# Mixer schedule: order of the branch-B projections within the branch-A heads, and the tick budgets that go with them

A Trainium2 kernel in Tile, reviewed for correctness before it was run.

## The reference

~~~python
import math
import jax, jax.numpy as jnp
from jax import lax
import numpy as np
D_MODEL = 1024
BATCH = 1
SEQ = 512
DEPTH = 2
HEAD_DIM = 64
Q_BLOCK = 128
SCALE = HEAD_DIM ** -0.5
A_HEADS = 4
B_HEADS = 6
C_HEADS = 6
D_PAIRS = ((128, 1), (512, 4), (2048, 16))
D_GROUPS = len(D_PAIRS)
D_HEADS_PER_GROUP = 2
D_HEADS = D_GROUPS * D_HEADS_PER_GROUP
N_BRANCH = 4
FFN_HIDDEN = 2816
REL_BUCKETS = 32
REL_MAX_DIST = 128
REL_HEADS = A_HEADS + D_HEADS
RMS_EPS = 1e-6
NEG_INF = -1e30
IN_SPLITS = (
    A_HEADS * 2 * HEAD_DIM, A_HEADS * 2 * HEAD_DIM, A_HEADS * 2 * HEAD_DIM,
    B_HEADS * HEAD_DIM, B_HEADS * HEAD_DIM, B_HEADS * HEAD_DIM,
    C_HEADS * HEAD_DIM, C_HEADS * HEAD_DIM, C_HEADS * HEAD_DIM, C_HEADS,
    D_HEADS * HEAD_DIM, D_HEADS * HEAD_DIM, D_HEADS * HEAD_DIM,
    N_BRANCH * D_MODEL,
)
D_IN = sum(IN_SPLITS)
BRANCH_WIDTHS = (A_HEADS * 2 * HEAD_DIM, B_HEADS * HEAD_DIM, C_HEADS * HEAD_DIM, D_HEADS_PER_GROUP * HEAD_DIM)
kernel_name = 'hybrid_gated_parallel_mixers'
def _offsets(sizes):
    return [int(v) for v in np.cumsum(sizes)[:-1]]
def rms_norm(x, g):
    xf = x.astype(jnp.float32)
    y = xf * lax.rsqrt(jnp.mean(xf * xf, axis=-1, keepdims=True) + RMS_EPS)
    return (y * g.astype(jnp.float32)).astype(x.dtype)
def swiglu(h, w_i, w_o):
    gate, up = jnp.split(h @ w_i, 2, axis=-1)
    return (jax.nn.silu(gate) * up) @ w_o
def split_heads(t, n):
    b, s, _ = t.shape
    return t.reshape(b, s, n, -1).transpose(0, 2, 1, 3)
def merge_heads(t):
    b, h, s, d = t.shape
    return t.transpose(0, 2, 1, 3).reshape(b, s, h * d)
def rel_bucket(n):
    max_exact = REL_BUCKETS // 2
    nf = jnp.maximum(n, 1).astype(jnp.float32)
    large = max_exact + (jnp.log(nf / max_exact) / math.log(REL_MAX_DIST / max_exact)
                         * (REL_BUCKETS - max_exact)).astype(jnp.int32)
    large = jnp.minimum(large, REL_BUCKETS - 1)
    return jnp.where(n < max_exact, n, large)
def causal_rel_bias(table, q0, kv_len):
    n = (q0 + jnp.arange(Q_BLOCK))[:, None] - jnp.arange(kv_len)[None, :]
    return jnp.moveaxis(table[rel_bucket(jnp.maximum(n, 0))], -1, 0).astype(jnp.float32)
def causal_mask(q0, kv_len, strict):
    t = (q0 + jnp.arange(Q_BLOCK))[:, None]
    s = jnp.arange(kv_len)[None, :]
    return s < t if strict else s <= t
def sweep_blocks(block_fn, seq):
    return jnp.concatenate([block_fn(i * Q_BLOCK, (i + 1) * Q_BLOCK) for i in range(seq // Q_BLOCK)], axis=2)
def diff_attention(q, k, v, q_gain, k_gain, lam_vecs, subln_gain, rel_table, lam_init):
    b, s, _ = q.shape
    q = rms_norm(q.reshape(b, s, A_HEADS, 2, HEAD_DIM), q_gain).transpose(0, 3, 2, 1, 4)
    k = rms_norm(k.reshape(b, s, A_HEADS, 2, HEAD_DIM), k_gain).transpose(0, 3, 2, 1, 4)
    v = split_heads(v, A_HEADS)
    lv = lam_vecs.astype(jnp.float32)
    lam = jnp.exp(jnp.sum(lv[0] * lv[1])) - jnp.exp(jnp.sum(lv[2] * lv[3])) + lam_init
    def block(q0, kv_len):
        sc = jnp.einsum('bmhqd,bmhkd->bmhqk', q[:, :, :, q0:q0 + Q_BLOCK], k[:, :, :, :kv_len],
                        preferred_element_type=jnp.float32) * SCALE + causal_rel_bias(rel_table, q0, kv_len)
        p = jax.nn.softmax(jnp.where(causal_mask(q0, kv_len, False), sc, NEG_INF), axis=-1)
        w = p[:, 0] - lam * p[:, 1]
        return jnp.einsum('bhqk,bhkd->bhqd', w.astype(v.dtype), v[:, :, :kv_len])
    o = sweep_blocks(block, s)
    o = rms_norm(o, subln_gain) * (1.0 - lam_init)
    return merge_heads(o)
def stick_breaking_attention(q, k, v):
    b, s, _ = q.shape
    q, k, v = split_heads(q, B_HEADS), split_heads(k, B_HEADS), split_heads(v, B_HEADS)
    def block(q0, kv_len):
        z = jnp.einsum('bhqd,bhkd->bhqk', q[:, :, q0:q0 + Q_BLOCK], k[:, :, :kv_len],
                       preferred_element_type=jnp.float32) * SCALE
        mask = causal_mask(q0, kv_len, True)
        u = jnp.where(mask, jax.nn.log_sigmoid(-z), 0.0)
        tail = lax.cumsum(u, axis=3, reverse=True) - u
        a = jnp.where(mask, jnp.exp(jax.nn.log_sigmoid(z) + tail), 0.0)
        return jnp.einsum('bhqk,bhkd->bhqd', a.astype(v.dtype), v[:, :, :kv_len])
    return merge_heads(sweep_blocks(block, s))
def forgetting_attention(q, k, v, f_logit, f_bias, q_gain, k_gain):
    b, s, _ = q.shape
    q = rms_norm(q.reshape(b, s, C_HEADS, HEAD_DIM), q_gain).transpose(0, 2, 1, 3)
    k = rms_norm(k.reshape(b, s, C_HEADS, HEAD_DIM), k_gain).transpose(0, 2, 1, 3)
    v = split_heads(v, C_HEADS)
    log_f = jax.nn.log_sigmoid((f_logit + f_bias).astype(jnp.float32))
    cum = jnp.cumsum(log_f, axis=1).transpose(0, 2, 1)
    def block(q0, kv_len):
        sc = jnp.einsum('bhqd,bhkd->bhqk', q[:, :, q0:q0 + Q_BLOCK], k[:, :, :kv_len],
                        preferred_element_type=jnp.float32) * SCALE
        sc = sc + cum[:, :, q0:q0 + Q_BLOCK, None] - cum[:, :, None, :kv_len]
        p = jax.nn.softmax(jnp.where(causal_mask(q0, kv_len, False), sc, NEG_INF), axis=-1)
        return jnp.einsum('bhqk,bhkd->bhqd', p.astype(v.dtype), v[:, :, :kv_len])
    return merge_heads(sweep_blocks(block, s))
def dilated_attention(q, k, v, q_gain, k_gain, rel_table):
    b, s, _ = q.shape
    shape5 = (b, s, D_GROUPS, D_HEADS_PER_GROUP, HEAD_DIM)
    q = rms_norm(q.reshape(shape5), q_gain)
    k = rms_norm(k.reshape(shape5), k_gain)
    v = v.reshape(shape5)
    outs, lses = [], []
    for g, (window, dilation) in enumerate(D_PAIRS):
        dist = dilation * jnp.arange(window // dilation + 1)
        bias = rel_table[rel_bucket(dist)][:, g * D_HEADS_PER_GROUP:(g + 1) * D_HEADS_PER_GROUP]
        bias = bias.T.astype(jnp.float32)
        qg, kg, vg = q[:, :, g], k[:, :, g], v[:, :, g]
        def block(q0):
            pos = q0 + jnp.arange(Q_BLOCK)[:, None] - dist[None, :]
            valid = pos >= 0
            idx = jnp.maximum(pos, 0)
            kb = jnp.take(kg, idx, axis=1)
            vb = jnp.take(vg, idx, axis=1)
            qb = lax.dynamic_slice_in_dim(qg, q0, Q_BLOCK, axis=1)
            sc = jnp.einsum('bqhd,bqkhd->bhqk', qb, kb, preferred_element_type=jnp.float32) * SCALE
            sc = jnp.where(valid, sc + bias[None, :, None, :], NEG_INF)
            m = jnp.max(sc, axis=-1, keepdims=True)
            e = jnp.exp(sc - m)
            l = jnp.sum(e, axis=-1, keepdims=True)
            o = jnp.einsum('bhqk,bqkhd->bqhd', (e / l).astype(vg.dtype), vb)
            lse = (m + jnp.log(l))[..., 0].transpose(0, 2, 1)
            return o, lse
        o, lse = lax.map(block, jnp.arange(s // Q_BLOCK) * Q_BLOCK)
        outs.append(o.transpose(1, 0, 2, 3, 4).reshape(b, s, D_HEADS_PER_GROUP, HEAD_DIM))
        lses.append(lse.transpose(1, 0, 2, 3).reshape(b, s, D_HEADS_PER_GROUP))
    alpha = jax.nn.softmax(jnp.stack(lses), axis=0)
    o = jnp.sum(alpha[..., None] * jnp.stack(outs).astype(jnp.float32), axis=0)
    return o.reshape(b, s, -1).astype(v.dtype)
def setup_inputs(seed: int = 0) -> dict:
    key = jax.random.key(seed)
    ks = iter(jax.random.split(key, 32))
    L, D = DEPTH, D_MODEL
    def nrm(shape, scale):
        return jax.random.normal(next(ks), shape, jnp.float32) * scale
    def gain(shape):
        return 1.0 + nrm(shape, 0.02)
    return {
        'x': nrm((BATCH, SEQ, D), 1.0),
        'rel_table': nrm((REL_BUCKETS, REL_HEADS), 0.2),
        'ffn1_norm': gain((L, D)),
        'ffn1_w_in': nrm((L, D, 2 * FFN_HIDDEN), D ** -0.5),
        'ffn1_w_out': nrm((L, FFN_HIDDEN, D), FFN_HIDDEN ** -0.5),
        'mix_norm': gain((L, D)),
        'w_in': nrm((L, D, D_IN), D ** -0.5),
        'gate_bias': nrm((L, N_BRANCH * D), 0.02),
        'forget_bias': 2.0 + nrm((L, C_HEADS), 0.1),
        'a_q_norm': gain((L, HEAD_DIM)),
        'a_k_norm': gain((L, HEAD_DIM)),
        'a_lambda': nrm((L, 4, HEAD_DIM), 0.1),
        'a_subln': gain((L, 2 * HEAD_DIM)),
        'c_q_norm': gain((L, HEAD_DIM)),
        'c_k_norm': gain((L, HEAD_DIM)),
        'd_q_norm': gain((L, HEAD_DIM)),
        'd_k_norm': gain((L, HEAD_DIM)),
        'w_branch': jnp.concatenate([nrm((L, w, D), w ** -0.5) for w in BRANCH_WIDTHS], axis=1),
        'w_out': nrm((L, D, D), D ** -0.5),
        'ffn2_norm': gain((L, D)),
        'ffn2_w_in': nrm((L, D, 2 * FFN_HIDDEN), D ** -0.5),
        'ffn2_w_out': nrm((L, FFN_HIDDEN, D), FFN_HIDDEN ** -0.5),
    }
def reference(x, rel_table, ffn1_norm, ffn1_w_in, ffn1_w_out, mix_norm, w_in, gate_bias, forget_bias,
              a_q_norm, a_k_norm, a_lambda, a_subln, c_q_norm, c_k_norm, d_q_norm, d_k_norm,
              w_branch, w_out, ffn2_norm, ffn2_w_in, ffn2_w_out):
    b, s, _ = x.shape
    in_idx = _offsets(IN_SPLITS)
    br_idx = _offsets(BRANCH_WIDTHS)
    for l in range(DEPTH):
        x = x + 0.5 * swiglu(rms_norm(x, ffn1_norm[l]), ffn1_w_in[l], ffn1_w_out[l])
        h = rms_norm(x, mix_norm[l])
        (aq, ak, av, bq, bk, bv, cq, ck, cv, cf, dq, dk, dv, gl) = jnp.split(h @ w_in[l], in_idx, axis=-1)
        lam_init = 0.8 - 0.6 * math.exp(-0.3 * l)
        oa = diff_attention(aq, ak, av, a_q_norm[l], a_k_norm[l], a_lambda[l], a_subln[l],
                            rel_table[:, :A_HEADS], lam_init)
        ob = stick_breaking_attention(bq, bk, bv)
        oc = forgetting_attention(cq, ck, cv, cf, forget_bias[l], c_q_norm[l], c_k_norm[l])
        od = dilated_attention(dq, dk, dv, d_q_norm[l], d_k_norm[l], rel_table[:, A_HEADS:])
        wa, wb, wc, wd = jnp.split(w_branch[l], br_idx, axis=0)
        gates = jax.nn.sigmoid(gl + gate_bias[l]).reshape(b, s, N_BRANCH, D_MODEL)
        merged = (gates[:, :, 0] * (oa @ wa) + gates[:, :, 1] * (ob @ wb)
                  + gates[:, :, 2] * (oc @ wc) + gates[:, :, 3] * (od @ wd))
        x = x + merged @ w_out[l]
        x = x + 0.5 * swiglu(rms_norm(x, ffn2_norm[l]), ffn2_w_in[l], ffn2_w_out[l])
    return x
_drawn_inputs = setup_inputs
def setup_inputs(seed=0):
    import zlib
    import numpy as np
    out = dict(_drawn_inputs(seed))
    spreads = {}
    factors = {'ffn1_norm': 4.053,
     'gate_bias': 8.0,
     'forget_bias': 32.288,
     'a_q_norm': 5.078,
     'a_k_norm': 4.835,
     'a_subln': 16.699,
     'c_q_norm': 8.0,
     'c_k_norm': 8.0,
     'd_q_norm': 8.0,
     'd_k_norm': 8.0,
     'ffn2_norm': 5.795}
    for name, (base, spread) in spreads.items():
        noise = np.random.default_rng([zlib.crc32(name.encode()), seed]).standard_normal(out[name].shape)
        drawn = base * np.exp(spread * noise) if base else spread * noise
        out[name] = __import__('jax').numpy.asarray(drawn.astype(out[name].dtype))
    for name, factor in factors.items():
        out[name] = (out[name] * factor).astype(out[name].dtype)
    return out
~~~

## The kernel before

This version deadlocked:

~~~text
DeadlockException: Deadlock detected!
Tile pl0B002_5122 (needed by I-5124, InstMemset from kernel.py::434) is waiting for a slot of tag 'pl' of pool 'mx0' (bufs=2); all of that tag's slots are held by pl0B000_4902, pl0B010_4953.
Tile v0B2_4495 (needed by I-4504, InstActivation from kernel.py::318) is waiting for a slot of tag 'v' of pool 'mx0' (bufs=4); all of that tag's slots are held by v0B0_4493, v0B1_4494, v0a2_3759, v0a3_4131.
Tile pqB000_4573 (needed by I-4580, InstMatmult from kernel.py::176) is waiting for a slot of tag 'mm' of pool 'psm' (bufs=4); all of that tag's slots are held by pt0bv0_4192, pt0bv1_4193, pt0bv2_4194, pt0bv3_4195.
Tile hibqk01_0_4876 (needed by I-4878, InstActivation from kernel.py::114) is waiting for a slot of tag 'hi' of pool 'wp' (bufs=4); all of that tag's slots are held by hibqk00_0_4576, hibqk00_4_4645, hibqk03_0_4708, hibqk03_4_4761.
Tile rawbqk04_4_4966 (needed by I-4967, InstDMACopy from kernel.py::110) is waiting for a slot of tag 'raw' of pool 'wp' (bufs=3); all of that tag's slots are held by rawbqk01_0_4874, rawbqk01_4_4892, rawbqk04_0_4940.
If the tiles on a line above must be live at the same time, raise bufs= for their tag or give some of them another tag.
  line 874, in kernel: with tile.TileContext(nc) as tc:
~~~

Parts that the change does not touch are left out, as marked.

~~~python
import math
from contextlib import ExitStack
import numpy as np
import concourse.bass as bass
import concourse.tile as tile
from concourse import mybir
from concourse._compat import with_exitstack
from concourse.masks import make_identity
F32 = mybir.dt.float32
F32R = mybir.dt.float32r
BF16 = mybir.dt.bfloat16
AF = mybir.ActivationFunctionType
ALU = mybir.AluOpType
AX = mybir.AxisListType
PSUM = bass.MemoryType.PSUM
DRAM = bass.MemoryType.DRAM
P = 128
D = 1024
S = 512
L = 2
HID = 2816
NK = D // P
NH = HID // P
NT = S // P
EPS = 1e-6
HP = 3000
LAG1 = 1
LAG2 = 1
NEG = -1e30
AH = 4
CW = 512
OFF = dict(aq=0, ak=512, av=1024, bq=1536, bk=1920, bv=2304, cq=2688, ck=3072, cv=3456,
           dq=3846, dk=4230, dv=4614, gl=4998)
BR_ROW = (0, 512, 896, 1280)
BR_K = (4, 3, 3, 1)
TOK_N = dict(a0=384, a1=384, a2=384, a3=384, bv=384, c0=390, c1=384, c2=384, d0=384, d1=384, d2=384)
UNITS = 2
D_PAIRS = ((128, 1), (512, 4), (2048, 16))
PV = dict(n1=0, nm=8, n2=16, gb=24, aq=56, ak=57, cq=58, ck=59, dq=60, dk=61, sub=62)
NPV = 63
D_W = (256, 128, 128)
D_L = (384, 256, 256)
A_L = 640
# ... lines 44 to 48 left out
def _one_hot(length, dist, valid):
    o = np.zeros((33, length), np.float32)
    for u in range(length):
        if valid[u]:
            o[int(_bucket(dist[u])), u] = 1.0
        else:
            o[32, u] = NEG
    return o
# ... lines 57 to 72 left out
def trunk_kernel(ctx: ExitStack, tc: tile.TileContext, a, out):
    nc = tc.nc
    cst = ctx.enter_context(tc.tile_pool(name="cst", bufs=1))
    per = ctx.enter_context(tc.tile_pool(name="per", bufs=1))
    wp = ctx.enter_context(tc.tile_pool(name="wp", bufs=4))
    drm = ctx.enter_context(tc.tile_pool(name="drm", bufs=1, space=DRAM))
    psm = ctx.enter_context(tc.tile_pool(name="psm", bufs=4, space=PSUM))
    psa = ctx.enter_context(tc.tile_pool(name="psa", bufs=2, space=PSUM))
    V = nc.vector
    A = nc.scalar
    T = nc.tensor
    ident = cst.tile([P, P], F32, name="ident")
    make_identity(nc, ident)
    ones = cst.tile([P, P], F32, name="ones")
    V.memset(ones, 1.0)
    epsc = cst.tile([P, 1], F32, name="epsc")
    V.memset(epsc, EPS)
    onec = cst.tile([P, 1], F32, name="onec")
    V.memset(onec, 1.0)
    zeroc = cst.tile([P, 1], F32, name="zeroc")
    V.memset(zeroc, 0.0)
    identb = cst.tile([P, P], BF16, name="identb")
    V.tensor_copy(identb, ident)
    maskb = cst.tile([P, 2, P], BF16, name="maskb")
    sel = cst.tile([2, P], F32, name="sel")
    pv = cst.tile([P, L, NPV], F32, name="pv")
    fb = cst.tile([P, L, 6], F32, name="fb")
    lamc = cst.tile([P, L], F32, name="lamc")
    skew = {}
    def mm_tile(name):
        return psm.tile([P, S], F32, tag="mm", name=name)
    def s_tile(name):
        return psa.tile([P, S], F32, tag="s", name=name)
    def t_tile(name):
        return psa.tile([P, S], F32, tag="t", name=name)
    def load_split(src, n, name):
        raw = wp.tile([P, CW], F32, tag="raw", name=f"raw{name}", bufs=3)
        nc.sync.dma_start(raw[:, :n], src)
        hi = wp.tile([P, CW], F32R, tag="hi", name=f"hi{name}")
        lo = wp.tile([P, CW], F32R, tag="lo", name=f"lo{name}")
# ... lines 113 to 116 left out
    def rsq_small(ss, n, inv, pool, name):
        v = pool.tile([P, 16], F32, tag="rv", name=f"rv{name}", bufs=2)
        y = pool.tile([P, 16], F32, tag="ry", name=f"ry{name}", bufs=3)
        t = pool.tile([P, 16], F32, tag="rt", name=f"rt{name}", bufs=2)
# ... lines 121 to 128 left out
    class Norm:
        def __init__(self, l, which, name):
            self.l, self.col, self.name = l, PV[which], name
            self.xh, self.xl = [], []
            self.ssq = per.tile([P, S], F32, tag="ssq", name=f"ssq{name}")
        def add(self, m, xt, alloc):
            if m == 0:
                A.activation(self.ssq, xt, AF.Square)
            else:
                sq = alloc(f"sq{self.name}_{m}")
                A.activation(sq, xt, AF.Square)
                V.tensor_tensor(self.ssq, self.ssq, sq, ALU.add)
            g = pv[:, self.l, self.col + m:self.col + m + 1]
            xh = per.tile([P, S], F32R, tag="xh", name=f"xh{self.name}_{m}", bufs=NK)
            xl = per.tile([P, S], F32R, tag="xl", name=f"xl{self.name}_{m}", bufs=NK)
# ... lines 144 to 147 left out
        def finish(self, cols=False):
            ps = s_tile(f"pn{self.name}")
            T.matmul(ps, ones, self.ssq, start=True, stop=True)
            self.rb = per.tile([P, S], F32, tag="rb", name=f"rb{self.name}")
            A.activation(self.rb, ps, AF.Sqrt, bias=epsc, scale=1.0 / D)
            V.reciprocal(self.rb, self.rb)
            if cols:
# ... lines 155 to 159 left out
                self.rc = per.tile([P, 2 * NT], F32, tag="rc", name=f"rc{self.name}")
# ... lines 161 to 168 left out
    def perm_view(x, order):
        return x if order == 0 else x.rearrange("p (j r) -> p r j", r=4)
    def perm_src(x, order):
        return x if order == 0 else x.rearrange("p (r j) -> p r j", r=4)
    def mm3(ps, hi, lo, c, xh, xl, first, last):
        wh = hi[:, c * P:(c + 1) * P]
# ... lines 175 to 190 left out
    def ffn(l, w_in, w_out, x, nrm, nxt, name, final, hook=None):
        with tc.tile_pool(name=f"ff{name}", bufs=2, reuse_waits="tile") as fp:
            fh, fl = [], []
            for j in range(NH):
                if j == 2 and hook is not None:
                    hook()
                pg = mm_tile(f"pg{name}{j}")
# ... lines 198 to 200 left out
                g = fp.tile([P, S], F32, tag="g", name=f"g{name}{j}")
                u = fp.tile([P, S], F32, tag="u", name=f"u{name}{j}")
# ... lines 203 to 206 left out
                h = fp.tile([P, S], F32R, tag="fh", name=f"fh{name}{j}", bufs=NH)
                lo = fp.tile([P, S], F32R, tag="fl", name=f"fl{name}{j}", bufs=NH)
# ... lines 209 to 212 left out
            for m in range(NK):
# ... lines 214 to 218 left out
                else:
                    nxt.add(m, x[m], lambda n: fp.tile([P, S], F32, tag="sq", name=n, bufs=2))
    def setup(l0x):
        with tc.tile_pool(name="setup", bufs=2) as sp:
            nc.gpsimd.dma_start(pv, a["pv"].rearrange("l p c -> p l c"))
            msk = sp.tile([P, 2, P], F32, name="msk")
# ... lines 225 to 231 left out
            lam = sp.tile([P, L, 4, 64], F32, name="lam")
            nc.gpsimd.dma_start(lam, a["a_lambda"].partition_broadcast(P))
            lp = sp.tile([P, L, 2, 64], F32, name="lp")
            V.tensor_tensor(lp, lam[:, :, 0::2, :], lam[:, :, 1::2, :], ALU.mult)
            ls = sp.tile([P, L, 2], F32, name="ls")
# ... lines 237 to 244 left out
    def setup_bias():
        with tc.tile_pool(name="setupb", bufs=2) as sp:
            tab = sp.tile([33, 10], F32, name="tab")
            V.memset(tab, 1.0)
            nc.gpsimd.dma_start(tab[0:32, :], a["rel_table"])
            ohl = A_L + sum(D_L)
            oh = sp.tile([33, ohl], F32, name="oh", bufs=1)
            nc.gpsimd.dma_start(oh, a["oh"])
# ... lines 253 to 258 left out
            for i, (h, o, ln, w, key) in enumerate(jobs):
                st = sp.tile([33, P], F32, tag="st", name=f"st{i}")
                V.tensor_copy(st, tab[:, h:h + 1].to_broadcast([33, P]))
                row = sp.tile([P, A_L], F32, tag="row", name=f"row{i}")
# ... lines 263 to 267 left out
                scr = drm.tile([P, ln], F32, name=f"scr{i}")
                nc.gpsimd.dma_start(scr, row[:, :ln])
                base = scr[:, :]
                skew[key] = bass.AP(tensor=base.tensor, offset=base.offset + 127, ap=[[ln - 1, P], [1, w]])
    def mixer(l, x, nrm, nxt, xs):
        with tc.tile_pool(name=f"mx{l}", bufs=1, reuse_waits="tile") as mp:
            def sb_tile(name):
                return mp.tile([P, S], F32, tag="sb", name=name, bufs=6)
            def st_tile(name, dt=F32R):
                return mp.tile([P, S], dt, tag="st", name=name, bufs=10)
            def bias_tile(name, srcs):
                t = mp.tile([P, S], F32, tag="bias", name=f"bias{l}{name}", bufs=4)
# ... lines 280 to 297 left out
            def evac_qk(ps, grp, order):
                res = []
                for t in range(NT):
                    v = mp.tile([P, 256], F32, tag="q1", name=f"q1{l}{grp}{t}", bufs=8)
# ... lines 302 to 305 left out
            def evac_v32(ps, grp, order):
                v = mp.tile([P, NT, P], F32, tag="v", name=f"v{l}{grp}", bufs=4)
# ... lines 308 to 319 left out
            def v_tile(name):
                return mp.tile([P, NT, 256], F32R, tag="v", name=f"v{l}{name}", bufs=4)
            def head_norm(tiles, name):
                nh = 4
                n = nh * NT
                ss = mp.tile([P, n], F32, tag="ss", name=f"ss{l}{name}", bufs=2)
# ... lines 326 to 339 left out
            def hi_of(dst, src, r0, gain):
                if gain is None:
                    A.activation(dst, src[r0:r0 + 64], AF.Copy)
                else:
                    A.activation(dst, src[r0:r0 + 64], AF.Copy, scale=gain[r0:r0 + 64])
            def lo_of(dst, src, r0, gain, h):
                h = h.bitcast(F32)
                if gain is None:
                    V.tensor_tensor(dst, src[r0:r0 + 64], h, ALU.subtract)
                else:
                    V.scalar_tensor_tensor(dst, src[r0:r0 + 64], gain[r0:r0 + 64], h, ALU.mult, ALU.subtract)
            def stack_q(src, gain, name):
# ... lines 352 to 367 left out
            def scores(qs, ks, hh, i, name, mask=None):
# ... lines 369 to 372 left out
                T.matmul(ps[:, :n], qs[hh][:, b], ks[hh][:, :n], start=True, stop=False)
                T.matmul(ps[:, :n], qs[hh][r0:r0 + 64, b], ks[2][r0:r0 + 64, :n], start=False, stop=mask is None)
                if mask is not None:
                    T.matmul(ps[:, b], identb, mask, start=False, stop=True)
                return ps[:, :(i + 1) * P]
            def proj_norm(key, grp, order, mix, extra=()):
                ps = []
                yield from proj_tok(grp, order, ps)
                tl = evac_qk(ps, grp, order)
                if mix == "c":
# ... lines 383 to 385 left out
                    if grp == "c0":
                        forget(ps)
                else:
                    v = evac_v32(ps, grp, order)
                head_norm(tl, grp)
# ... lines 391 to 393 left out
                def feat(j):
                    g = (gq, gk)[j]
                    pt = feat_psum(tl, j * P, f"{grp}{j}")
                    if mix == "d":
                        res[j] = st_tile(f"D{l}{grp}{j}", F32)
                        V.tensor_scalar(res[j], pt, g, None, ALU.mult)
                    else:
                        res[j] = (stack_q, stack_k)[j](pt, g, grp)
                    if j == 1:
                        ready[key] = tuple(res)
                at(1, lambda: feat(0))
                at(2, lambda: feat(1))
            def softmax_row(ps, bias, w, lsum, mx, name):
                e = sb_tile(f"e{l}{name}")
                V.tensor_tensor_reduce(e[:, :w], ps, bias, 1.0, -3.0e38, ALU.add, ALU.max, accum_out=mx)
                nm = mp.tile([P, 1], F32, tag="nm", name=f"nm{l}{name}", bufs=4)
# ... lines 410 to 417 left out
            def probs_t(e, nb, name):
                pt = transposed(e, nb, name)
                r = mp.tile([P, 4, 256], F32, tag="ph", name=f"pT{l}{name}", bufs=2)
# ... lines 421 to 423 left out
            class Weighted:
                def __init__(self, o, v, hh, name):
                    self.o, self.v, self.hh, self.name = o, v, hh, name
                def row(self, e, i):
                    c = (i % 2) * P
                    nm = f"{self.name}{i}"
                    if c == 0:
                        self.h = mp.tile([P, 4, 256], F32R, tag="ph", name=f"ph{l}{nm}", bufs=2)
                        self.lo = mp.tile([P, 4, 256], F32R, tag="pl", name=f"pl{l}{nm}", bufs=2)
# ... lines 433 to 438 left out
                def flush(self, i):
# ... lines 440 to 445 left out
                    t = mp.tile([P, 256], F32, tag="oc", name=f"oc{l}{self.name}{i}", bufs=1)
# ... lines 447 to 449 left out
            def raw_o(name):
                return mp.tile([P, NT, P], F32, tag="oraw", name=f"o{l}{name}", bufs=2)
# ... lines 452 to 456 left out
            def o_split(src, name, gain=None):
                h = mp.tile([P, S], F32R, tag="oh", name=f"oh{l}{name}", bufs=7)
                lo = mp.tile([P, S], F32R, tag="ol", name=f"ol{l}{name}", bufs=7)
                if gain is None:
                    A.activation(h, src, AF.Copy)
                    V.tensor_tensor(lo, src, h.bitcast(F32), ALU.subtract)
                else:
                    A.activation(h, src, AF.Copy, scale=gain)
                    V.scalar_tensor_tensor(lo, src, gain, h.bitcast(F32), ALU.mult, ALU.subtract)
# ... lines 466 to 468 left out
            def unit(b, m):
# ... lines 470 to 474 left out
                g = mp.tile([P, S], F32, tag="g", name=f"gt{l}{b}{m}", bufs=3)
# ... lines 476 to 489 left out
                with tc.high_priority(offset=HP):
                    if b == 0:
                        t = per.tile([P, S], F32, tag="x", name=f"acc{l}{m}", bufs=NK)
                        acc.append(t)
                        V.tensor_tensor(t, po, g, ALU.mult)
                    else:
                        V.tensor_tensor(g, po, g, ALU.mult)
                        V.tensor_tensor(acc[m], acc[m], g, ALU.add)
# ... lines 498 to 508 left out
            def rows_a(h):
# ... lines 510 to 512 left out
                def row(i):
                    w = (i + 1) * P
                    ls = mp.tile([P, 4], F32, tag="ls", name=f"lsA{l}{h}{i}", bufs=6)
                    es = []
                    for m in range(2):
                        ps = scores(q, k, m, i, f"A{h}{i}{m}")
                        mx = mp.tile([P, 1], F32, tag="mx", name=f"mxA{l}{h}{i}{m}", bufs=4)
# ... lines 520 to 536 left out
                def norm():
# ... lines 538 to 540 left out
                    ss = mp.tile([P, 16], F32, tag="ss", name=f"ssA{l}{h}", bufs=2)
# ... lines 542 to 547 left out
            vb = []
            def proj_bv():
                ps = []
                yield from proj_tok("bv", 0, ps)
                vb.extend(v_tile(f"B{j}") for j in range(3))
                for t in range(NT):
                    for j in range(3):
                        evac_v(ps, t, P * j, vb[j])
            def proj_b(f):
                res = []
                for j, c in enumerate((f, 3 + f)):
                    ps = mm_tile(f"pqB{l}{f}{j}")
                    yield from chain_steps(ps, a["w_bqk"][l, c], nrm.xh, nrm.xl, f"bqk{l}{c}")
                    q = sb_tile(f"qkB{l}{c}")
                    with tc.high_priority(offset=HP):
                        if j == 0:
                            V.scalar_tensor_tensor(q, ps, 0.125, nrm.rb, ALU.mult, ALU.mult)
                        else:
                            V.tensor_tensor(q, ps, nrm.rb, ALU.mult)
                    res.append((stack_k if j else stack_q)(q, None, f"B{f}"))
                at(2, lambda: ready.__setitem__(("b", f), res))
            def pair_rows(o, v, name, out, score):
                wv = [Weighted(o, v, hh, f"{name}{hh}") for hh in range(2)]
                def row(i, hh):
                    e = score(i, hh)
                    def trans():
                        wv[hh].row(e, i)
                        if i % 2:
                            at(LAG2, av)
                    def av():
                        wv[hh].flush(i)
                        if hh == 1 and i == NT - 1:
                            out.append(o_split(o, name))
                    at(LAG1, trans)
                return [lambda i=i, hh=hh: row(i, hh) for i in range(NT) for hh in range(2)]
            def rows_b(f):
                q, k = ready["b", f]
                o = raw_o(f"B{f}").rearrange("p t d -> p (t d)")
                def score(i, hh):
                    w = (i + 1) * P
                    nm = f"B{f}{i}{hh}"
                    ps = scores(q, k, hh, i, nm, maskb[:, 0, :])
                    e = sb_tile(f"e{l}{nm}")
                    r = sb_tile(f"r{l}{nm}")
                    A.activation(e[:, :w], ps, AF.Abs)
                    A.activation(e[:, :w], e[:, :w], AF.Exp, scale=-1.0)
                    A.activation(e[:, :w], e[:, :w], AF.Ln, bias=onec)
                    V.tensor_scalar(r[:, :w], ps, 0.0, None, ALU.max)
                    V.tensor_tensor_scan(r[:, :w][:, ::-1], e[:, :w][:, ::-1], r[:, :w][:, ::-1], 0.0,
                                         ALU.add, ALU.add)
                    V.tensor_tensor(e[:, :w], ps, r[:, :w], ALU.subtract)
                    A.activation(e[:, :w], e[:, :w], AF.Exp)
                    return e
                return pair_rows(o, vb[f], f"B{f}", outs[1], score)
            fcd = []
            def forget(ps):
                fu = mp.tile([P, NT, 6], F32, tag="fu", name=f"fu{l}")
                fr = mp.tile([P, NT, 6], F32, tag="fr", name=f"fr{l}")
                for t in range(NT):
                    V.scalar_tensor_tensor(fu[:, t, :], ps[t][:, 384:390], rcol(0, t), fb[:, l, :],
                                           ALU.mult, ALU.add)
                A.activation(fr, fu, AF.Relu, scale=-1.0)
                A.activation(fu, fu, AF.Abs)
                A.activation(fu, fu, AF.Exp, scale=-1.0)
                A.activation(fu, fu, AF.Ln, bias=onec)
                V.tensor_tensor(fu, fu, fr, ALU.add)
                def cum():
                    pf = t_tile(f"pfl{l}")
                    for t in range(NT):
                        T.transpose(pf[:6, t * P:(t + 1) * P], fu[:, t, :], ident)
                    fc = sb_tile(f"fc{l}")
                    V.tensor_tensor_scan(fc[:6], pf[:6, :], zeroc[:6, :].to_broadcast([6, S]), 0.0, ALU.add, ALU.add)
                    fd = drm.tile([6, S], F32, name=f"fcd{l}")
                    nc.gpsimd.dma_start(fd, fc[:6])
                    fcd.append(fd)
                at(1, cum)
            def rows_c(f):
                q, k, v = ready["c", f]
                o = raw_o(f"C{f}").rearrange("p t d -> p (t d)")
                ngc = [bias_tile(f"C{f}{hh}", [(0, fcd[0][2 * f + hh, :].partition_broadcast(P))]) for hh in range(2)]
                def score(i, hh):
                    w = (i + 1) * P
                    nm = f"C{f}{i}{hh}"
                    ps = scores(q, k, hh, i, nm, maskb[:, 1, :])
                    ls = mp.tile([P, 4], F32, tag="ls", name=f"ls{l}{nm}", bufs=6)
                    mx = mp.tile([P, 1], F32, tag="mx", name=f"mx{l}{nm}", bufs=4)
                    e = softmax_row(ps, ngc[hh][:, :w], w, ls[:, 0:1], mx, nm)
                    V.reciprocal(ls[:, 1:2], ls[:, 0:1])
                    V.tensor_scalar(e[:, :w], e[:, :w], ls[:, 1:2], None, ALU.mult)
                    return e
                return pair_rows(o, v, f"C{f}", outs[2], score)
            dot, dls = [], []
            def proj_d(g):
                biases["d", g] = [bias_tile(f"D{g}{hh}", [(0, skew["d", g, hh])]) for hh in range(2)]
                yield from proj_norm(("d", g), f"d{g}", min(g, 1), "d")
            def rows_d(g):
                qd, kd, v = ready["d", g]
                bias = biases["d", g]
                order = min(g, 1)
                o = raw_o(f"D{g}")
                ls = mp.tile([P, NT, 2], F32, tag="lsC", name=f"lsD{l}{g}", bufs=2)
                mxs = mp.tile([P, NT, 2], F32, tag="mxD", name=f"mxD{l}{g}", bufs=2)
                def row(i, hh):
                    b0 = max(0, i - 1) if g == 0 else i
                    nb = i - b0 + 1
                    w = nb * P
                    r0 = hh * 64
                    nm = f"D{g}{i}{hh}"
                    ps = s_tile(f"s{l}{nm}")
                    T.matmul(ps[:, :w], qd[r0:r0 + 64, i * P:(i + 1) * P], kd[r0:r0 + 64, b0 * P:(i + 1) * P],
                             start=True, stop=True)
                    e = softmax_row(ps[:, :w], bias[hh][:, D_W[g] - w:D_W[g]], w, ls[:, i, hh:hh + 1],
                                    mxs[:, i, hh:hh + 1], nm)
                    def trans():
                        pT = probs_t(e, nb, nm)
                        at(LAG2, lambda: av(pT))
                    def av(pT):
                        po = t_tile(f"po{l}{nm}")
                        for b in range(nb):
                            T.matmul(po[:, :64], pT[:, b * P:(b + 1) * P], v[:, b0 + b, r0:r0 + 64],
                                     start=b == 0, stop=b == nb - 1)
                        A.activation(o[:, i, r0:r0 + 64], po[:, :64], AF.Copy)
                        if i == NT - 1 and hh == 1:
                            close()
                    at(LAG1, trans)
                def close():
                    rl = mp.tile([P, NT, 2], F32, tag="rlD", name=f"rlD{l}{g}", bufs=2)
                    V.reciprocal(rl, ls)
                    o4 = o.rearrange("p t (h d) -> p t h d", d=64)
                    V.tensor_tensor(o4, o4, rl.unsqueeze(3).to_broadcast([P, NT, 2, 64]), ALU.mult)
                    A.activation(ls, ls, AF.Ln)
                    V.tensor_tensor(mxs, mxs, ls, ALU.add)
                    at(1, turn)
                def turn():
                    pl = t_tile(f"pls{l}{g}")
                    for i in range(NT):
                        T.transpose(pl[:2, i * P:(i + 1) * P], mxs[:, i, :], ident)
                    dl = mp.tile([2, S], F32, tag="row", name=f"dl{l}{g}", bufs=3)
                    V.tensor_copy(perm_view(dl, order), perm_src(pl[:2, :], order))
                    dls.append(dl)
                    pt = heads_t(o, f"D{g}")
                    od = mp.tile([P, S], F32, tag="v", name=f"dot{l}{g}", bufs=4)
                    V.tensor_copy(perm_view(od, order), perm_src(pt, order))
                    dot.append(od)
                    if g == 2:
                        merge_d()
                return [lambda i=i, hh=hh: row(i, hh) for i in range(NT) for hh in range(2)]
            def merge_d():
                dm = sb_tile(f"dm{l}")[:2]
                V.tensor_tensor(dm, dls[0], dls[1], ALU.max)
                V.tensor_tensor(dm, dm, dls[2], ALU.max)
                for g in range(3):
                    V.tensor_tensor(dls[g], dls[g], dm, ALU.subtract)
                    A.activation(dls[g], dls[g], AF.Exp)
                V.tensor_tensor(dm, dls[0], dls[1], ALU.add)
                V.tensor_tensor(dm, dm, dls[2], ALU.add)
                V.reciprocal(dm, dm)
                for g in range(3):
                    V.tensor_tensor(dls[g], dls[g], dm, ALU.mult)
                    ad = drm.tile([2, S], F32, name=f"ad{l}{g}")
                    nc.gpsimd.dma_start(ad, dls[g])
                    al = sb_tile(f"al{l}{g}")
                    for hh in range(2):
                        nc.gpsimd.dma_start(al[64 * hh:64 * hh + 64], ad[hh, :].partition_broadcast(64))
                    V.tensor_tensor(dot[g], dot[g], al, ALU.mult)
                V.tensor_tensor(dot[0], dot[0], dot[1], ALU.add)
                V.tensor_tensor(dot[0], dot[0], dot[2], ALU.add)
                outs[3].append(o_split(dot[0], "D"))
            def units(b, m0, m1):
                return [(b, unit(b, m)) for m in range(m0, m1)]
            def fill(items, budget):
                spent = 0.0
                while items and spent < budget:
                    b, gen = items[0]
                    if b is not None and len(outs[b]) < BR_K[b]:
                        break
                    cost = next(gen, None)
                    if cost is None:
                        items.pop(0)
                    else:
                        spent += cost
                return spent
            def tick(first, items, budget):
                now[0] += 1
                todo = later.pop(now[0], []) + ([first] if first else [])
                debt = 0.0
                for j, fn in enumerate(todo):
                    fn()
                    share = budget / len(todo)
                    debt += fill(items, share - debt) - share
                if not todo:
                    fill(items, budget)
            work = []
            plan = [(("a", h), rows_a) for h in range(4)]
            plan += [(("b", f), rows_b) for f in range(3)]
            plan += [(("c", f), rows_c) for f in range(3)]
            plan += [(("d", g), rows_d) for g in range(3)]
            p = {("a", h): (None, proj_a(h)) for h in range(4)}
            p.update({("b", f): (None, proj_b(f)) for f in range(3)})
            p.update({("c", f): (None, proj_norm(("c", f), f"c{f}", 0, "c")) for f in range(3)})
            p.update({("d", g): (None, proj_d(g)) for g in range(3)})
            during = {
                ("a", 0): [p["a", 2]], ("a", 1): [p["a", 3]], ("a", 2): [(None, proj_bv())],
                ("a", 3): [p["b", 0]],
                ("b", 0): [p["b", 1]] + units(0, 0, 2), ("b", 1): [p["b", 2]] + units(0, 2, 5),
                ("b", 2): [p["c", 0]] + units(0, 5, 8),
                ("c", 0): [p["c", 1]] + units(1, 0, 2), ("c", 1): [p["c", 2]] + units(1, 2, 5),
                ("c", 2): [p["d", 0]] + units(1, 5, 8),
                ("d", 0): [p["d", 1]] + units(2, 0, 2), ("d", 1): [p["d", 2]] + units(2, 2, 5),
                ("d", 2): units(2, 5, 6),
            }
            cost = {"a": 15.7, "b": 10.4, "c": 15.8, "d": 15.7}
            ucost = (7.8, 7.2, 7.2, 5.9)
            with tc.manual_schedule(engines={T.engine}):
                fill([p["a", 0]], 1e9)
                items = [p["a", 1]]
                while ("a", 0) not in ready or items:
                    tick(None, items, 4.0)
                items = []
                for key, rows in plan:
                    while key not in ready:
                        tick(None, items, 4.0)
                    rs = rows(key[1])
                    new = during[key]
                    total = sum(15.7 if g is None else ucost[g] for g, _ in new)
                    if key[0] in "ab" and new and new[0][0] is None and key != ("a", 2) and key != ("b", 2) \
                            and key not in (("a", 0), ("a", 1)):
                        total -= 5.3
                    items += new
                    for r in rs:
                        tick(r, items, total / len(rs))
                items += units(2, 6, 8) + units(3, 0, 8)
                while items or any(t > now[0] for t in later):
                    tick(None, items, 4.0)
            mh, ml = [], []
            for m in range(NK):
                if m < 7:
                    h = mp.tile([P, S], F32R, tag="oh", name=f"mh{l}{m}", bufs=7)
                    lo = mp.tile([P, S], F32R, tag="ol", name=f"ml{l}{m}", bufs=7)
                else:
                    h = mp.tile([P, S], F32R, tag="st", name=f"mh{l}{m}", bufs=10)
                    lo = mp.tile([P, S], F32R, tag="st", name=f"ml{l}{m}", bufs=10)
                A.activation(h, acc[m], AF.Copy)
                V.tensor_tensor(lo, acc[m], h.bitcast(F32), ALU.subtract)
                mh.append(h)
                ml.append(lo)
            xn = []
            for m in range(NK):
                xr = sb_tile(f"xr{l}{m}")
                nc.gpsimd.dma_start(xr, xs[m])
                po = mm_tile(f"pmo{l}{m}")
                chain(po, a["w_out"][l, m], mh, ml, f"mo{l}{m}")
                t = per.tile([P, S], F32, tag="x", name=f"xn{l}{m}", bufs=NK)
                V.tensor_tensor(t, po, xr, ALU.add)
                xn.append(t)
                nxt.add(m, t, sb_tile)
            return xn
    setup(None)
    x = []
    nrm = Norm(0, "n1", "f1_0")
    with tc.tile_pool(name="first", bufs=2) as fp:
        for m in range(NK):
            t = per.tile([P, S], F32, tag="x", name=f"x{m}", bufs=NK)
            nc.scalar.dma_start(t, a["x"][m])
            x.append(t)
            nrm.add(m, t, lambda n: fp.tile([P, S], F32, tag="sq", name=n))
    nrm.finish()
    for l in range(L):
        nxt = Norm(l, "nm", f"m_{l}")
        ffn(l, a["f1_in"], a["f1_out"], x, nrm, nxt, f"a{l}", False, setup_bias if l == 0 else None)
        nxt.finish(cols=True)
        xs = [drm.tile([P, S], F32, name=f"xs{l}{m}") for m in range(NK)]
        for m in range(NK):
            nc.gpsimd.dma_start(xs[m], x[m])
        nrm, nxt = nxt, Norm(l, "n2", f"f2_{l}")
        x = mixer(l, x, nrm, nxt, xs)
        nxt.finish()
        nrm = nxt
        last = l == L - 1
        nxt = None if last else Norm(l + 1, "n1", f"f1_{l + 1}")
        ffn(l, a["f2_in"], a["f2_out"], x, nrm, nxt, f"b{l}", last)
        if not last:
            nxt.finish()
            nrm = nxt
def _tiles(w):
    l, k, n = w.shape
    return w.reshape(l, k // P, P, n // P, P).transpose(0, 3, 2, 1, 4).reshape(l, n // P, P, k)
def _layout(i):
    i = {k: np.asarray(v) for k, v in i.items()}
    r = {"x": i["x"][0].T.reshape(NK, P, S)}
    for n, s in (("f1", "ffn1"), ("f2", "ffn2")):
        t = _tiles(i[s + "_w_in"])
        r[n + "_in"] = np.stack([t[:, :NH], t[:, NH:]], 2)
        r[n + "_out"] = _tiles(i[s + "_w_out"])
    w = i["w_in"]
    for g, n in TOK_N.items():
        if g == "bv":
            cols = [(OFF["bv"], n)]
        else:
            cols = [(OFF[g[0] + o] + int(g[1]) * P, P) for o in "qkv"]
            if g == "c0":
                cols.append((OFF["cv"] + 384, 6))
        r["w_tok_" + g] = np.concatenate([w[:, :, o:o + c] for o, c in cols], 2).reshape(L, NK, P, n)
    r["w_bqk"] = _tiles(w[:, :, OFF["bq"]:OFF["bv"]])
    r["w_gate"] = _tiles(w[:, :, OFF["gl"]:])
    for b in range(4):
        t = _tiles(i["w_branch"][:, BR_ROW[b]:BR_ROW[b] + BR_K[b] * P])
        r[f"w_br{b}"] = t.transpose(0, 2, 1, 3).reshape(L, P, NK * BR_K[b] * P)
    r["w_out"] = _tiles(i["w_out"])
    cols = [i[n].reshape(L, -1, P) for n in ("ffn1_norm", "mix_norm", "ffn2_norm", "gate_bias")]
    cols += [np.concatenate([i[n], i[n]], 1)[:, None, :]
             for n in ("a_q_norm", "a_k_norm", "c_q_norm", "c_k_norm", "d_q_norm", "d_k_norm")]
    cols.append(i["a_subln"][:, None, :])
    r["pv"] = np.concatenate(cols, 1).transpose(0, 2, 1)
    for n in ("rel_table", "forget_bias", "a_lambda"):
        r[n] = i[n]
    r["oh"], r["masks"], r["sel"] = _shape_consts()
    return {k: np.ascontiguousarray(v) for k, v in r.items()}
def kernel(**inputs):
    import concourse.bacc as bacc
    from concourse.bass_utils import run_bass_kernel_spmd
    nc = bacc.Bacc("TRN2", target_bir_lowering=False, num_devices=1)
    arrays = {f"in_{k}": v for k, v in _layout(inputs).items()}
    aps = {k[3:]: nc.dram_tensor(k, v.shape, mybir.dt.from_np(v.dtype), kind="ExternalInput").ap()
           for k, v in arrays.items()}
    out = nc.dram_tensor("out_y", (NK, P, S), F32, kind="ExternalOutput").ap()
    with tile.TileContext(nc) as tc:
        trunk_kernel(tc, aps, out)
    r = run_bass_kernel_spmd(nc, [arrays], core_ids=[0])
    y = np.asarray(r.results[0]["out_y"])
    return np.ascontiguousarray(y.reshape(D, S).T)[None]
~~~

## The change

The change removes the slot deadlock by moving the shared B value projection `proj_bv` one head later, so that its three `v` tiles are written when only head a3's `v` is still live. The query/key projection of B head pair 0 takes its place beside head a2. The filler budgets are restated to match: 10.4 for a `proj_b`, 15.7 for a token projection. The unused `cost` table is dropped.

~~~diff
--- before.py
+++ after.py
@@ -746,18 +746,17 @@
             p.update({("b", f): (None, proj_b(f)) for f in range(3)})
             p.update({("c", f): (None, proj_norm(("c", f), f"c{f}", 0, "c")) for f in range(3)})
             p.update({("d", g): (None, proj_d(g)) for g in range(3)})
             during = {
-                ("a", 0): [p["a", 2]], ("a", 1): [p["a", 3]], ("a", 2): [(None, proj_bv())],
-                ("a", 3): [p["b", 0]],
+                ("a", 0): [p["a", 2]], ("a", 1): [p["a", 3]], ("a", 2): [p["b", 0]],
+                ("a", 3): [(None, proj_bv())],
                 ("b", 0): [p["b", 1]] + units(0, 0, 2), ("b", 1): [p["b", 2]] + units(0, 2, 5),
                 ("b", 2): [p["c", 0]] + units(0, 5, 8),
                 ("c", 0): [p["c", 1]] + units(1, 0, 2), ("c", 1): [p["c", 2]] + units(1, 2, 5),
                 ("c", 2): [p["d", 0]] + units(1, 5, 8),
                 ("d", 0): [p["d", 1]] + units(2, 0, 2), ("d", 1): [p["d", 2]] + units(2, 2, 5),
                 ("d", 2): units(2, 5, 6),
             }
-            cost = {"a": 15.7, "b": 10.4, "c": 15.8, "d": 15.7}
             ucost = (7.8, 7.2, 7.2, 5.9)
             with tc.manual_schedule(engines={T.engine}):
                 fill([p["a", 0]], 1e9)
                 items = [p["a", 1]]
@@ -768,12 +767,10 @@
                     while key not in ready:
                         tick(None, items, 4.0)
                     rs = rows(key[1])
                     new = during[key]
-                    total = sum(15.7 if g is None else ucost[g] for g, _ in new)
-                    if key[0] in "ab" and new and new[0][0] is None and key != ("a", 2) and key != ("b", 2) \
-                            and key not in (("a", 0), ("a", 1)):
-                        total -= 5.3
+                    total = sum((10.4 if key in (("a", 2), ("b", 0), ("b", 1)) else 15.7) if g is None else ucost[g]
+                                for g, _ in new)
                     items += new
                     for r in rs:
                         tick(r, items, total / len(rs))
                 items += units(2, 6, 8) + units(3, 0, 8)
~~~

## The check

The check is the build for the chip, then a run in the instruction-level simulator with its race detector on. The run must end, and the outputs must be finite and agree with the reference within bounds. The ways it can end:

A. it passes
B. a data race: two accesses to the same memory (SBUF, PSUM or DRAM) that nothing orders, a PSUM bank conflict among them
C. a semaphore race: a wait that different increments can meet, or an increment or clear that is not ordered with a wait and can change what the wait sees
D. deadlock or hang: instructions wait on each other for ever, whether the build finds the cycle, the simulator stops, or the run times out
E. NaN or inf turns up in an output or on the way
F. wrong values: finite, but they differ from the reference by more than the check allows
G. a read of memory that was never written or still holds another tile's data, or an access out of bounds
H. the build refuses the kernel: no space, an operand or instruction that the hardware rules do not allow, or a check of the builder such as low-precision accumulation
I. the chip stops the program with an error

## The review, before the run

**The old cycle.** `proj_bv` ended inside a2. Its evacuation needs three `v` slots of four, and a2 and a3 held two. a2's `v` is freed by its last `av`, which falls in a3's second tick (LAG1 + LAG2). TensorE runs in program order, and `pqB000` came before that `av`. It waited for an `mm` slot that only the blocked evacuation could free.

**`v` now (4 slots).**
- `proj_bv` spreads over a3's four ticks, and its tail writes B0, B1, B2. a0 and a1 are long free.
- a2's last `av` precedes, in TensorE order, the next `mm` user (`pqB10`, in b0). Live tiles are a3, B0, B1, B2: exactly four.
- c0 is written during b2, after a3, and B0 by then, have been freed.
- In the d phase the peak is three: d1, dot0, d2, then d2, dot0, dot1, then dot0, dot1, dot2. All fit.

**`vb[f]` readiness.** `rows_b` evaluates `vb[f]` when it is called, and `ready["b", 0]` no longer implies that `proj_bv` has finished. If it ran past a3, the build would stop with an IndexError.
- `tick` spends at least its budget while items remain and `fill` does not stop at its `outs` test. Four ticks therefore spend at least 15.7.
- The old report shows that budget suffices. `v0B0` is 4493, and the first `v0B2` write is 4504, so each `evac_v` takes at most four ids and twelve of them end by about 4543. `pqB000` is 4573.
- Other code ran in that gap. Had the tail spilled into a3, `fill` would have gone straight on to `pqB000`. So `proj_bv` finished within one A head at this budget.
- `p["b", 0]` in a2 has budget 10.4. The `ucost` values point to sixteen steps of about 0.65, so at most its cost-free tail spills into a3.

**`st` (10 slots).** This is the new pressure point. `scores` uses two query and three key tiles per set, so a2 and a3 hold all ten.
- b0's `stack_q` arrives in mid-a2 and must wait for a2's row-3 scores, the last reads of that set. It runs on ScalarE and VectorE, outside `manual_schedule`.
- PSUM is not held meanwhile, because `pq` is evacuated first into `q = sb_tile(...)`.
- a3's `feat` calls land in about a2's first two ticks, before b0's first chain ends, so the tag order holds.

**`sb` (6 slots).** While `stack_q` waits, `qkB0` holds one slot. Two A rows in flight hold four. That makes five, so a2's last scores still run and release `st`. `qkB3` follows after those scores or close to them.

**`mm` and PSUM.** `mm` has 4 slots and `s` and `t` have 2 each: eight one-bank tiles, which is all that the Trainium skill's PSUM page gives. `pqB00` and `pqB01` drain into `sb` before or while `pt0bv*` take their slots. No drain depends on a later TensorE instruction.

**`ph`/`pl` (2 each).** a3's last `av` is queued before B's first `trans` in b0's second tick. Each flush precedes the next pair's `trans` by one tick.

**`oraw`, `oh`/`ol`, `bias`.** Their order is unchanged. a2's raw output is drained before B0 first writes its own.

**Budgets.** b0 and b1 keep 10.4 plus units, and b2 and later keep 15.7. The `cost` dict had no visible reader, since `fill` has its own local.

**Values.** Only issue order changes. `proj_b` and `proj_bv` read the same `nrm` tiles. The stick-breaking chain (`Abs`, `Exp`, `Ln`, reversed scan, subtract, `Exp`) matches the reference. Nothing new is read unwritten, and every new cross-engine edge is between Tile-tracked tiles.

**Least trust.** The old build stopped inside the A-to-B handover, so its report says nothing about slots in the C and D phases. By count they fit, but part of that code is not shown. After that comes the implicit link between `vb` and a3's budget.

Chances: A 0.69, B 0.02, C 0.01, D 0.16, E 0.01, F 0.05, G 0.01, H 0.04, I 0.01.

Forecast: A.

## The result

The version passed the check.

## Why

**The old cycle, in code order.**
- The order is: `pt0bv0_4192` to `pt0bv3_4195`, then `v0B0_4493` to `v0B2_4495`, then `pqB000_4573`, then the last `av` of head a2.
- The report gives no number for that `av`. Its place follows from `LAG1 = 1` and `LAG2 = 1`: two ticks after a2's last row, so a3's second tick. This takes `rows_a` to use the same lags as `pair_rows`; those lines are left out.
- `v0B2` waited for a `v` slot, and a2 and a3 held two of the four. a2's slot needed its last `av`.
- On TensorE, kept in program order by `tc.manual_schedule(engines={T.engine})`, that `av` stood behind `pqB000`. `pqB000` waited for an `mm` slot held by the four `pt0bv` tiles, whose evacuation was waiting for `v0B2`.
- The `pl`, `hi` and `raw` lines of the report fit as work backed up behind this.

**Why it is gone.** `("a", 3): [(None, proj_bv())]` puts the `pt0bv` tiles into a3. The first `mm` request after them in the printed code is the next `proj_b`, in b0. a2's last `av` precedes that on TensorE, so no `mm` request that needs the evacuation stands ahead of it. The live `v` tiles are then a3, B0, B1 and B2: four of `bufs=4`.

**The link from `vb` to the budget.** Before, `proj_bv` stood ahead of `p["b", 0]` in the queue, so `ready["b", 0]` implied a full `vb`. Now it does not, and `rows_b` reads `vb[f]` when it is called. What covers it is the new `total`.
- a2 goes from 15.7 to 10.4, and a3 from 10.4 to 15.7.
- b0 stays at 10.4 + 15.6 = 26.0 and b1 at 10.4 + 23.4 = 33.8.

`fill` goes on until its share is spent, and `debt` takes off only what was spent beyond a share, so a head spends at least its total while items remain and `fill` does not stop at its `outs` test, which a `None` item such as `proj_bv` skips. `vb.extend` follows all of `proj_tok` with no yield after it, so a filled `vb` means a finished `proj_bv`. The build completed, so `vb` was filled before `rows_b` in both layers.

The small slip here would be to swap the two `during` entries and keep the old `total -= 5.3`. a3 would then give 10.4 to work that the `total` line rates at 15.7, and `vb[0]` would very likely raise an IndexError (not run).

**Query and key slots.** `st` has ten slots, and a2 and a3 use five each. The `stack_q` of b0 waits for a2's last scores, which need `sb` for their rows. With one `qkB` tile held, two A rows in flight, taken at two `sb` tiles a row (those lines are left out), make five `sb` tiles; with both `qkB` tiles held they make six, which still fits `bufs=6`. `pqB000` and `pqB001` drain into `sb`, so `mm` is free for `pt0bv`.

**Values.** Each generator issues the same operations on the same inputs. Only the order between generators moves.

**Not settled.**
- No run shows the swap without the new budgets, or the old order with five `v` slots.
- The pass reports no slot occupancy, so the counts for `st`, `sb` and the C and D phases come from reading, and part of that code is left out.
- The cost of one `proj_bv` step is not shown, so the margin in a3 is unknown.

## On a chip

No chip run is shown, so it stays open whether the tick budgets match real engine times; the code sets them as plain constants. The Trainium skill's page "ScalarE: Activation LUTs" reports a measured `exp` error of up to 165 ULP on trn2, and nothing shown tells whether the simulated `Exp` and `Ln` chains carry that error.

## The review in hindsight

The review was right, and one step decided it: "a2's last `av` precedes, in TensorE order, the next `mm` user". It looked for the order between the `av` that the blocked evacuation waited for and the next request for `mm`, which is exactly what the old report turned on, and did not stop at a count of `v` slots. It also saw that `vb[f]` had lost its implied guard, and it used the tile numbers of the old report to argue that one A head's budget suffices.

Three places were thin. "`qkB3` follows after those scores or close to them" leaves a case open; counting it gives six `sb` tiles, which fits. The budget paragraph says what b0, b1 and b2 keep, but not that a2 and a3 exchange 15.7 and 10.4; the `vb[f]` part uses both new figures without saying that they moved, although a3's rise is what protects `vb[0]`. Placing a2's last `av` in a3's second tick takes the lags of `rows_a` to equal those of `pair_rows`, and those lines were not there to check.

## What to carry to other kernels

When one engine is held to program order, a slot count alone does not rule out a deadlock: find the instruction that frees the slot and check that nothing ahead of it on that engine needs what the waiter still holds. When two producers in a work queue are swapped, look for consumers that relied on one being finished because the other was ready. Move any budget tied to the old position together with the work.
